# A change to a kernel

A Trainium2 kernel in Tile. Each change is traced through the code before it is run; then its result is given, and at the end why.

## The inputs

From the reference program:

~~~python
D_MODEL = 2048
BATCH = 1
SEQ = 256
DEPTH = 1
DEC_BATCH = 8
DEC_SEQ = 8
PAST_LEN = 2048
PAGE_SIZE = 128
MIX_WIDTH = D_MODEL
RET_WIDTH = MIX_WIDTH // 2
CONV_WIDTH = MIX_WIDTH - RET_WIDTH
RET_HEADS = 8
RET_DIM = RET_WIDTH // RET_HEADS
RET_CHUNK = 128
CONV_K = 3
ROPE_BASE = 10000.0
N_MEM = 256
XA_HEADS = 4
XA_DIM = D_MODEL // XA_HEADS
D_FF = -(-8 * D_MODEL // (3 * 256)) * 256
IN_COLS = 4 * RET_WIDTH + 3 * CONV_WIDTH
RMS_EPS = 1e-6
GN_EPS = 1e-5
kernel_name = "hybrid_retention_shortconv_memxattn_step"
_drawn_inputs = setup_inputs
def setup_inputs(seed: int = 0) -> dict:
    key = jax.random.key(seed)
    ks = jax.random.split(key, 24)
    f32 = jnp.float32
    def nrm(k, shape, scale=1.0):
        return jax.random.normal(k, shape, f32) * scale
    def gain(k, shape):
        return 1.0 + 0.05 * jax.random.normal(k, shape, f32)
    return {
        "x_prompt": nrm(ks[0], (BATCH, SEQ, D_MODEL)),
        "x_sample": nrm(ks[1], (DEC_BATCH, DEC_SEQ, D_MODEL)),
        "mem_prompt": nrm(ks[2], (BATCH, N_MEM, D_MODEL)),
        "state_ret": nrm(ks[3], (DEPTH, DEC_BATCH, RET_HEADS, RET_DIM, RET_DIM)),
        "state_conv": nrm(ks[4], (DEPTH, DEC_BATCH, CONV_K - 1, CONV_WIDTH)),
        "cache_mem_k": nrm(ks[5], (DEPTH, DEC_BATCH, N_MEM, XA_HEADS, XA_DIM)),
        "cache_mem_v": nrm(ks[6], (DEPTH, DEC_BATCH, N_MEM, XA_HEADS, XA_DIM)),
        "ln_mix_g": gain(ks[7], (DEPTH, D_MODEL)),
        "w_in": nrm(ks[8], (DEPTH, D_MODEL, IN_COLS), D_MODEL ** -0.5),
        "conv_w": nrm(ks[9], (DEPTH, CONV_K, CONV_WIDTH), CONV_K ** -0.5),
        "ret_gn_g": gain(ks[10], (DEPTH, RET_WIDTH)),
        "w_mix_out": nrm(ks[11], (DEPTH, MIX_WIDTH, D_MODEL), MIX_WIDTH ** -0.5),
        "ln_mem_g": gain(ks[12], (DEPTH, D_MODEL)),
        "ln_xa_g": gain(ks[13], (DEPTH, D_MODEL)),
        "w_xq": nrm(ks[14], (DEPTH, D_MODEL, D_MODEL), D_MODEL ** -0.5),
        "w_mk": nrm(ks[15], (DEPTH, D_MODEL, D_MODEL), D_MODEL ** -0.5),
        "w_mv": nrm(ks[16], (DEPTH, D_MODEL, D_MODEL), D_MODEL ** -0.5),
        "w_xo": nrm(ks[17], (DEPTH, D_MODEL, D_MODEL), D_MODEL ** -0.5),
        "ln_ffn_g": gain(ks[18], (DEPTH, D_MODEL)),
        "w_gate": nrm(ks[19], (DEPTH, D_MODEL, D_FF), D_MODEL ** -0.5),
        "w_up": nrm(ks[20], (DEPTH, D_MODEL, D_FF), D_MODEL ** -0.5),
        "w_down": nrm(ks[21], (DEPTH, D_FF, D_MODEL), D_FF ** -0.5),
        "final_g": gain(ks[22], (D_MODEL,)),
    }
def setup_inputs(seed=0):
    import zlib
    import numpy as np
    out = dict(_drawn_inputs(seed))
    spreads = {}
    factors = {'ret_gn_g': 3.284, 'ln_xa_g': 8.0, 'ln_ffn_g': 2.779}
    for name, (base, spread) in spreads.items():
        noise = np.random.default_rng([zlib.crc32(name.encode()), seed]).standard_normal(out[name].shape)
        drawn = base * np.exp(spread * noise) if base else spread * noise
        out[name] = __import__('jax').numpy.asarray(drawn.astype(out[name].dtype))
    for name, factor in factors.items():
        out[name] = (out[name] * factor).astype(out[name].dtype)
    return out
~~~

## The kernel

This version passes the check below. Parts that the changes do not touch are left out, as marked.

~~~python
from collections import deque
from contextlib import ExitStack
import numpy as np
import concourse.bass as bass
import concourse.tile as tile
from concourse import mybir
from concourse.masks import make_identity
from concourse._compat import with_exitstack
F32 = mybir.dt.float32
F32R = mybir.dt.float32r
AF = mybir.ActivationFunctionType
ALU = mybir.AluOpType
AX = mybir.AxisListType
ENG = mybir.EngineType
PSUM = bass.MemoryType.PSUM
P = 128
D = 2048
KT = D // P
TP = 256
NB, TS = 8, 8
T = TP + NB * TS
NM = 256
H, HD = 8, 128
RW = H * HD
XH, XD = 4, 512
DFF = 5632
PAST = 2048
EPS = 1e-6
GEPS = 1e-5
PADDED = 3 * P
PHASES = ((0, 8), (8, 7), (15, 7))
X_COLS = (256, 256, 512, 512, 512)
RATE_RET, RATE_XQ, RATE_KV = 0.45, 1.0, 1.0
PACE = 5
LN_MIX, LN_MEM, LN_XA, LN_FFN, LN_OUT, GN_G, CONV_W = 0, 16, 32, 48, 64, 80, 88
N_ROWS = 112
def decays():
    h = np.arange(H, dtype=np.float32)
    return np.log((1.0 - 2.0 ** (-5.0 - h)).astype(np.float32)).astype(np.float64)
def shape_constants():
    half = HD // 2
    inv = (10000.0 ** (-np.arange(half) / half)).astype(np.float32)
    pos = np.concatenate([np.arange(TP), np.tile(PAST + np.arange(TS), NB)]).astype(np.float32)
    ang = (inv[:, None] * pos[None, :]).astype(np.float64)
    cos, sin = np.cos(ang), np.sin(ang)
    rot = np.stack([np.concatenate([cos, cos]), np.concatenate([-sin, sin])], 1)
    lg = decays()
    scale = HD ** -0.5
    i = np.arange(TP)
    rel = i[None, :] - i[:, None]
    row = np.arange(P)
    b = 2 * (row // 32) + (row % 32) // TS
    t = row % TS
    real = row % 32 < 2 * TS
    rel_s = t[None, :] - t[:, None]
    live_s = real[:, None] & real[None, :] & (b[:, None] == b[None, :]) & (rel_s >= 0)
    ret = np.zeros((H, P, 772))
    for h in range(H):
        g = lg[h]
        full = np.where(rel >= 0, np.exp(np.maximum(rel, 0) * g), 0.0) * scale
        ret[h, :, 0:256] = full[0:P]
        ret[h, :, 256:384] = full[P:, P:]
        ret[h, :, 384:512] = np.where(live_s, np.exp(np.maximum(rel_s, 0) * g), 0.0) * scale
        for p in range(2):
            mine = real & (b % 2 == p)
            ret[h, :, 512 + P * p:640 + P * p] = np.where(mine, np.exp((t + 1) * g), 0.0)[None, :]
            ret[h, :, 768 + p] = np.exp((TP - 1 - P * p - row) * g) * scale
            ret[h, :, 770 + p] = np.where(mine, np.exp((TS - 1 - t) * g), 0.0) * scale
    own = np.stack([real & (b % 2 == p) for p in range(2)], 1)
    return rot.astype(np.float32), ret.astype(np.float32), own.astype(np.float32)
class Weights:
    def __init__(self, nc, raw_pool, part_pool, plan, load_ahead, split_ahead):
        self.nc, self.raw_pool, self.part_pool, self.plan = nc, raw_pool, part_pool, plan
        self.load_ahead, self.split_ahead = load_ahead, split_ahead
        self.raw, self.parts, self.subs = {}, {}, []
        for n, (w, k0, kc, c0, cc) in enumerate(plan):
            step = max(1, 512 // cc)
            for s in range(0, kc, step):
                self.subs.append((n, s, min(step, kc - s)))
        self.loaded = self.split = self.used = 0
    def load_to(self, n):
        while self.loaded < min(n, len(self.plan)):
            w, k0, kc, c0, cc = self.plan[self.loaded]
            raw = self.raw_pool.tile([P, kc, cc], F32, tag="w_raw", name=f"w_raw{self.loaded}")
            self.nc.sync.dma_start(
                out=raw,
                in_=w[k0 * P:(k0 + kc) * P, c0:c0 + cc].rearrange("(k p) c -> p k c", p=P),
            )
            self.raw[self.loaded] = raw
            self.loaded += 1
    def split_to(self, n):
        while self.split < min(n, len(self.subs)):
            c, s, kc = self.subs[self.split]
            self.load_to(c + 1 + self.load_ahead)
            cc = self.plan[c][4]
            src = self.raw[c][:, s:s + kc, :]
            hi = self.part_pool.tile([P, kc, cc], F32R, tag="w_hi", name=f"w_hi{self.split}")
            lo = self.part_pool.tile([P, kc, cc], F32R, tag="w_lo", name=f"w_lo{self.split}")
            self.nc.scalar.copy(out=hi, in_=src)
            self.nc.vector.tensor_tensor(out=lo, in0=src, in1=hi.bitcast(F32), op=ALU.subtract)
            self.parts[self.split] = (hi, lo)
            self.split += 1
    def next(self):
        n = self.used
        self.used += 1
        self.split_to(n + 1 + self.split_ahead)
        c, s, kc = self.subs[n]
        hi, lo = self.parts.pop(n)
        return self.plan[c][1] + s, kc, hi, lo
@with_exitstack
def step_kernel(ctx, tc, a, o):
    nc = tc.nc
    V, S, G, PE, DMA, OUT = nc.vector, nc.scalar, nc.gpsimd, nc.tensor, nc.sync, nc.gpsimd
    lg = decays()
    ctx.enter_context(tc.manual_schedule(engines={ENG.PE, ENG.Activation, ENG.DVE}))
    const = ctx.enter_context(tc.tile_pool(name="const", bufs=1))
    state = ctx.enter_context(tc.tile_pool(name="state", bufs=1))
    wraw = ctx.enter_context(tc.tile_pool(name="wraw", bufs=4))
    wpart = ctx.enter_context(tc.tile_pool(name="wpart", bufs=5))
    small = ctx.enter_context(tc.tile_pool(name="small", bufs=2))
    psacc = ctx.enter_context(tc.tile_pool(name="psacc", bufs=4, space=PSUM))
    psmix = ctx.enter_context(tc.tile_pool(name="psmix", bufs=4, space=PSUM))
    count = [0]
    def uid(s):
        count[0] += 1
        return f"{s}_{count[0]}"
    def acc_tile():
        return psacc.tile([P, 512], F32, tag="acc", name=uid("acc"))
    def mix_tile():
        return psmix.tile([P, 512], F32, tag="mix", name=uid("mix"))
    def mm3(out, ah, al, bh, bl, start, stop):
        PE.matmul(out, ah, bh, start=start, stop=False)
        PE.matmul(out, ah, bl, start=False, stop=False)
        PE.matmul(out, al, bh, start=False, stop=stop)
# ... lines 135 to 156 left out
    for p0, npair in PHASES:
# ... lines 158 to 160 left out
        for g in range(8):
            k, left = 2 * p0, 2 * npair
            while left:
                n = min(4, left)
                plan.append((w_down, k, n, 256 * g, 256))
                k, left = k + n, left - n
# ... lines 167 to 169 left out
    def tick(rate):
        credit[0] = min(credit[0] + rate, max(2.0, rate))
        while credit[0] >= 1.0 and background:
            try:
                next(background[0])
            except StopIteration:
                background.popleft()
            else:
                credit[0] -= 1.0
    def drain():
        while background:
            credit[0] = 1.0
            tick(0.0)
    ident = const.tile([P, P], F32, name="ident")
    make_identity(nc, ident)
    ones = const.tile([P, P], F32, name="ones")
    V.memset(ones, 1.0)
    mean_col = const.tile([P, 1], F32, name="mean_col")
    V.memset(mean_col, 1.0 / D)
    neg_half = const.tile([P, 4], F32, name="neg_half")
    V.memset(neg_half, -0.5)
    gains = const.tile([P, N_ROWS], F32, name="gains")
    x_res = state.tile([P, KT, T], F32, name="x_res")
    a_hi = state.tile([P, KT, T], F32R, name="a_hi")
    a_lo = state.tile([P, KT, T], F32R, name="a_lo")
    def gain(base, k):
        return gains[:, base + k:base + k + 1]
    def split_gain(hi, lo, src, g):
        S.activation(out=hi, in_=src, func=AF.Copy, scale=g)
        V.scalar_tensor_tensor(out=lo, in0=src, scalar=g, in1=hi.bitcast(F32), op0=ALU.mult,
                               op1=ALU.subtract)
    def split(hi, lo, src):
        S.copy(out=hi, in_=src)
        V.tensor_tensor(out=lo, in0=src, in1=hi.bitcast(F32), op=ALU.subtract)
    def inv_root(out, var, eps):
        n = var.shape[-1]
        v = small.tile([P, n], F32, tag="inv_root", name=uid("inv_root"))
        V.tensor_scalar(out=v, in0=var, scalar1=eps, scalar2=None, op0=ALU.add)
        G.tensor_tensor(out=out, in0=v, in1=neg_half[:, 0:n], op=ALU.pow)
    def across(dst, cols, scale=None):
        diags = []
        for j in range(3):
            n = min(P, T - P * j)
            diag = small.tile([P, P], F32, tag="diag", name=uid("diag"), bufs=3)
            V.tensor_scalar(out=diag[:n, :n], in0=ident[:n, :n], scalar1=cols[:n, j:j + 1],
                            scalar2=scale, op0=ALU.mult, op1=ALU.bypass if scale is None else ALU.mult)
            diags.append(diag)
        yield
        ps = mix_tile()
        for j, diag in enumerate(diags):
            n = min(P, T - P * j)
            PE.matmul(ps[:, P * j:P * j + n], ones[:n, :], diag[:n, :n], start=True, stop=True)
        S.copy(out=dst, in_=ps[:, 0:T])
    def token_stats(*sqs):
        ps = mix_tile()
        for j in range(3):
            n = min(P, T - P * j)
            for i, sq in enumerate(sqs):
                PE.matmul(ps[:n, j:j + 1], sq[:, P * j:P * j + n], mean_col, start=(i == 0),
                          stop=(i == len(sqs) - 1))
        v = small.tile([P, 3], F32, tag="tok_v", name=uid("tok_v"))
        V.memset(v[64:P, 2:3], 1.0)
        V.tensor_scalar(out=v[:, 0:2], in0=ps[:, 0:2], scalar1=EPS, scalar2=None, op0=ALU.add)
        V.tensor_scalar(out=v[0:64, 2:3], in0=ps[0:64, 2:3], scalar1=EPS, scalar2=None, op0=ALU.add)
        r = small.tile([P, 3], F32, tag="tok_r", name=uid("tok_r"))
        G.tensor_tensor(out=r, in0=v, in1=neg_half[:, 0:3], op=ALU.pow)
        return r
    def add_square(sq, x, first):
        if first:
            S.activation(out=sq, in_=x, func=AF.Square)
        else:
            t = small.tile([P, T], F32, tag="sq_t", name=uid("sq_t"), bufs=1)
            S.activation(out=t, in_=x, func=AF.Square)
            G.tensor_tensor(out=sq, in0=sq, in1=t, op=ALU.add)
    r_tab = const.tile([P, T], F32, name="r_tab")
    sq_sum = const.tile([P, T], F32, name="sq_sum")
    mixer = ExitStack()
    mixc = mixer.enter_context(tc.tile_pool(name="mixc", bufs=1))
    r_sq = mixc.tile([P, T], F32, name="r_sq")
    rot_c = mixc.tile([P, T], F32, name="rot_c")
    rot_s = mixc.tile([P, T], F32, name="rot_s")
    conv0 = mixc.tile([P, 8, 2 * NB], F32, name="conv0")
    loading = ExitStack()
    ld = loading.enter_context(tc.tile_pool(name="ld", bufs=1, side="right"))
    rot = ld.tile([P, 2, T], F32, name="rot")
    conv_buf = ld.tile([2 * NB, RW], F32, name="conv_buf")
    ssq_x = ld.tile([P, 3, len(X_COLS)], F32, name="ssq_x")
    V.memset(ssq_x, 0.0)
    rows = [ld.tile([n, P], F32, name=f"rows{i}") for i, n in enumerate((KT, N_ROWS - KT))]
    DMA.dma_start(out=rows[0], in_=a["ln_mix_g"][0].rearrange("(r c) -> r c", c=P))
    for at, name in ((LN_MEM, "ln_mem_g"), (LN_XA, "ln_xa_g"), (LN_FFN, "ln_ffn_g"),
                     (LN_OUT, "final_g"), (GN_G, "ret_gn_g")):
        src = a[name] if name == "final_g" else a[name][0]
        n = src.shape[0] // P
        OUT.dma_start(out=rows[1][at - KT:at - KT + n, :], in_=src.rearrange("(r c) -> r c", c=P))
    OUT.dma_start(out=rows[1][CONV_W - KT:N_ROWS - KT, :],
                  in_=a["conv_w"][0].rearrange("k (r c) -> (k r) c", c=P))
    x_tok = []
    def load_x():
        c0, cc = sum(X_COLS[:len(x_tok)]), X_COLS[len(x_tok)]
        x = ld.tile([P, 3, cc], F32, name=uid("x_tok"))
        DMA.dma_start(out=x[:, 0:2, :], in_=a["x_prompt"][0].rearrange("(j p) d -> p j d", p=P)
                      [:, :, c0:c0 + cc])
        DMA.dma_start(out=x[0:64, 2, :], in_=a["x_sample"].rearrange("b t d -> (b t) d")
                      [:, c0:c0 + cc])
        x_tok.append(x)
    load_x()
    ws.load_to(1)
    load_x()
    load_x()
    ws.load_to(2)
    load_x()
    ws.load_to(3)
    load_x()
    DMA.dma_start(out=rot, in_=a["rot"])
    DMA.dma_start(out=conv_buf, in_=a["state_conv"][0].rearrange("b k c -> (b k) c"))
    def put_gains(i):
        n0, n = (0, KT) if i == 0 else (KT, N_ROWS - KT)
        ps = mix_tile()
        PE.transpose(ps[:, 0:n], rows[i], ident[0:n, 0:n])
        V.tensor_copy(out=gains[:, n0:n0 + n], in_=ps[:, 0:n])
    def token_squares():
        for c, x in enumerate(x_tok):
            for j in range(3):
                n = min(P, T - P * j)
                junk = ld.tile([P, 512], F32, tag="junk", name=uid("junk"), bufs=2)
                S.activation(out=junk[:n, 0:X_COLS[c]], in_=x[:n, j, :], func=AF.Square,
                             accum_out=ssq_x[:n, j, c:c + 1])
                yield
    def token_tiles(k0):
# ... lines 300 to 303 left out
        for k in (k0, k0 + 1):
            at = P * k - c0
            ps = mix_tile()
            for j in range(3):
                n = min(P, T - P * j)
                PE.transpose(ps[:, P * j:P * j + n], x_tok[c][:n, j, at:at + P], ident[:n, :n])
            made.append(ps)
        for k, ps in zip((k0, k0 + 1), made):
            S.activation(out=a_hi[:, k, :], in_=ps[:, 0:T], func=AF.Copy, scale=gain(LN_MIX, k))
            V.scalar_tensor_tensor(out=a_lo[:, k, :], in0=ps[:, 0:T], scalar=gain(LN_MIX, k),
                                   in1=a_hi[:, k, :].bitcast(F32), op0=ALU.mult, op1=ALU.subtract)
        def keep():
            S.copy(out=x_res[:, k0, :], in_=made[0][:, 0:T])
            V.tensor_copy(out=x_res[:, k0 + 1, :], in_=made[1][:, 0:T])
        return keep
    def token_norms():
        for _ in range(3):
            yield
        s_x = ld.tile([P, 3], F32, name="s_x")
        V.tensor_reduce(out=s_x, in_=ssq_x, axis=AX.X, op=ALU.add)
        V.tensor_scalar(out=s_x, in0=s_x, scalar1=1.0 / D, scalar2=None, op0=ALU.mult)
        r_x = ld.tile([P, 3], F32, name="r_x")
# ... lines 326 to 328 left out
        V.tensor_tensor(out=rot_c, in0=rot[:, 0, :], in1=r_tab, op=ALU.mult)
        V.tensor_tensor(out=rot_s, in0=rot[:, 1, :], in1=r_tab, op=ALU.mult)
        V.tensor_tensor(out=r_sq, in0=r_tab, in1=r_tab, op=ALU.mult)
        yield
    def conv_start():
        put_gains(1)
        yield
        ps = mix_tile()
        for c in range(8):
            PE.transpose(ps[:, 16 * c:16 * c + 16], conv_buf[:, P * c:P * c + P],
                         ident[0:16, 0:16])
        V.tensor_copy(out=conv0, in_=ps[:, 0:P].rearrange("p (c n) -> p c n", n=16))
        yield
    def product(xh, xl, nk, rate, k_first=0):
        acc = [acc_tile() for _ in range(2)]
        continue_product(acc, xh, xl, nk, rate, 0, nk, k_first)
        return acc
    def continue_product(acc, xh, xl, nk, rate, k_from, k_to, k_first=0):
        done = k_from
        while done < k_to:
            k, kc, hi, lo = ws.next()
            for kk in range(kc):
                i = k - k_first + kk
                for j in range(2):
                    mm3(acc[j][:, 0:T], hi[:, kk, P * j:P * j + P], lo[:, kk, P * j:P * j + P],
                        xh[:, i, :], xl[:, i, :], i == 0, i == nk - 1)
            done += kc
            tick(rate)
    def real16(ap):
        return ap.rearrange("p (j r) -> p j r", r=32)[:, :, 0:16]
    def by16(ap):
        return ap.rearrange("p (j r) -> p j r", r=16)
    with tc.tile_pool(name="ret", bufs=2, reuse_waits="tile") as ret:
        def retention_head(h, q, k, v, sg):
            cst = ret.tile([P, 772], F32, tag="ret_c", name=uid("ret_c"), bufs=1)
            DMA.dma_start(out=cst, in_=a["ret"][h])
            s0 = ret.tile([P, NB, HD], F32, tag="s0", name=uid("s0"), bufs=1)
            DMA.dma_start(out=s0, in_=a["state_ret"][0, :, h].rearrange("b d e -> d b e"))
            ps_k, ps_v, ps_s = mix_tile(), mix_tile(), mix_tile()
            for i in range(3):
                PE.transpose(ps_k[:, P * i:P * i + P], k[:, P * i:P * i + P], ident)
            for i in range(3):
                PE.transpose(ps_v[:, P * i:P * i + P], v[:, P * i:P * i + P], ident)
            PE.matmul(ps_s[:, 0:256], k[:, 0:P], q[:, 0:256], start=True, stop=True)
            PE.matmul(ps_s[:, 256:384], k[:, P:256], q[:, P:256], start=True, stop=True)
            PE.matmul(ps_s[:, 384:512], k[:, 256:384], q[:, 256:384], start=True, stop=True)
            v_tok = ret.tile([P, 3, HD], F32, tag="v_tok", name=uid("v_tok"), bufs=1)
            S.copy(out=v_tok, in_=ps_v[:, 0:PADDED].rearrange("p (i e) -> p i e", e=HD))
            k_tok = ret.tile([P, 4, HD], F32, tag="k_tok", name=uid("k_tok"), bufs=1)
            for i in range(4):
                j = min(i, 2)
                S.activation(out=k_tok[:, i, :], in_=ps_k[:, P * j:P * j + P], func=AF.Copy,
                             scale=cst[:, 768 + i:769 + i])
            sc = ret.tile([P, 512], F32, tag="sc", name=uid("sc"), bufs=1)
            V.tensor_tensor(out=sc, in0=ps_s, in1=cst[:, 0:512], op=ALU.mult)
            qm = ret.tile([P, 2, P], F32, tag="qm", name=uid("qm"), bufs=1)
            for p in range(2):
                V.tensor_tensor(out=qm[:, p, :], in0=q[:, 256:384],
                                in1=cst[:, 512 + P * p:640 + P * p], op=ALU.mult)
            yield
            ps_o = mix_tile()
            PE.matmul(ps_o[:, 0:P], sc[:, 0:P], v_tok[:, 0, :], start=True, stop=True)
            PE.matmul(ps_o[:, P:256], sc[:, P:256], v_tok[:, 0, :], start=True, stop=False)
            PE.matmul(ps_o[:, P:256], sc[:, 256:384], v_tok[:, 1, :], start=False, stop=True)
            PE.matmul(ps_o[:, 256:384], sc[:, 384:512], v_tok[:, 2, :], start=True, stop=False,
                      skip_group_check=True)
            for p in range(2):
                for j in range(4):
                    PE.matmul(ps_o[32 * j:32 * j + 32, 256:384], qm[:, p, 32 * j:32 * j + 32],
                              s0[:, 2 * j + p, :], start=False, stop=(p == 1),
                              tile_position=(0, 32 * j), skip_group_check=True)
            st = ret.tile([P, 3, 6], F32, tag="gn_st", name=uid("gn_st"), bufs=1)
            mv = ret.tile([P, 3, 2], F32, tag="gn_mv", name=uid("gn_mv"))
# ... lines 402 to 405 left out
            rs = ret.tile([P, 3], F32, tag="gn_rs", name=uid("gn_rs"))
            inv_root(rs, mv[:, :, 1], GEPS)
            on = ret.tile([P, 3, HD], F32, tag="on", name=uid("on"), bufs=1)
            for i in range(3):
                V.tensor_scalar(out=on[:, i, :], in0=ps_o[:, P * i:P * i + P],
                                scalar1=mv[:, i, 0:1], scalar2=rs[:, i:i + 1],
                                op0=ALU.subtract, op1=ALU.mult)
            yield
            yield
            ps_p = mix_tile()
            PE.matmul(ps_p[:, 0:HD], k_tok[:, 0, :], v_tok[:, 0, :], start=True, stop=False)
            PE.matmul(ps_p[:, 0:HD], k_tok[:, 1, :], v_tok[:, 1, :], start=False, stop=True)
            sp = ret.tile([P, HD], F32, tag="sp", name=uid("sp"), bufs=1)
            S.copy(out=sp, in_=ps_p[:, 0:HD])
            OUT.dma_start(out=o["ret_p"][0, 0, h], in_=sp)
            ps_t = mix_tile()
            for i in range(3):
                PE.transpose(ps_t[:, P * i:P * i + P], on[:, i, :], ident)
            r = ret.tile([P, T], F32, tag="mixed", name=uid("mixed"))
            V.scalar_tensor_tensor(out=r[:, 0:TP], in0=ps_t[:, 0:TP], scalar=gain(GN_G, h),
                                   in1=sg[:, 0:TP], op0=ALU.mult, op1=ALU.mult)
            V.scalar_tensor_tensor(out=by16(r[:, TP:T]), in0=real16(ps_t[:, TP:PADDED]),
                                   scalar=gain(GN_G, h), in1=by16(sg[:, TP:T]), op0=ALU.mult,
                                   op1=ALU.mult)
            split(b_hi[:, h, :], b_lo[:, h, :], r)
            yield
            ps_n = [mix_tile() for _ in range(4)]
            for p in range(2):
                for j in range(4):
                    PE.matmul(ps_n[j][:, P * p:P * p + P], k_tok[32 * j:32 * j + 32, 2 + p, :],
                              v_tok[32 * j:32 * j + 32, 2, :], start=True, stop=True,
                              tile_position=(32 * j, 0))
            sn = ret.tile([P, NB, HD], F32, tag="sn", name=uid("sn"), bufs=1)
            for j in range(4):
                V.scalar_tensor_tensor(
                    out=sn[:, 2 * j:2 * j + 2, :], in0=s0[:, 2 * j:2 * j + 2, :],
                    scalar=float(np.exp(TS * lg[h])),
                    in1=ps_n[j][:, 0:256].rearrange("p (b e) -> p b e", e=HD),
                    op0=ALU.mult, op1=ALU.add)
            OUT.dma_start(out=o["ret_s"][0, :, h].rearrange("b d e -> d b e"), in_=sn)
            yield
        def rotated(acc, name):
            made, out = [], []
            for ps in acc:
                sw = ret.tile([P, T], F32, tag="sw", name=uid("sw"))
                S.copy(out=sw[0:64, :], in_=ps[64:P, 0:T])
                S.copy(out=sw[64:P, :], in_=ps[0:64, 0:T])
                t1 = ret.tile([P, T], F32, tag="t1", name=uid("t1"))
                V.tensor_tensor(out=t1, in0=ps[:, 0:T], in1=rot_c, op=ALU.mult)
                G.tensor_tensor(out=sw, in0=sw, in1=rot_s, op=ALU.mult)
                r = ret.tile([P, PADDED], F32, tag=name, name=uid(name), bufs=4)
                G.memset(r[:, TP:PADDED], 0.0)
                made.append((r, t1, sw))
                out.append(r)
            def sums():
                yield
                for r, t1, sw in made:
                    V.tensor_tensor(out=r[:, 0:TP], in0=t1[:, 0:TP], in1=sw[:, 0:TP], op=ALU.add)
                    V.tensor_tensor(out=real16(r[:, TP:PADDED]), in0=by16(t1[:, TP:T]),
                                    in1=by16(sw[:, TP:T]), op=ALU.add)
                yield
            background.appendleft(sums())
            return out
        def first_product(acc):
            ps = mix_tile()
            for _ in range(6):
                PE.matmul(ps[:, 0:P], ones, ones, start=True, stop=True)
            S.copy(out=gains[:, 0:1], in_=ones[:, 0:1])
            put_gains(0)
            ws.split_ahead = 1
# ... lines 476 to 489 left out
        for pair in range(4):
# ... lines 491 to 504 left out
            for ps in product(a_hi, a_lo, KT, RATE_RET):
                r = ret.tile([P, PADDED], F32, tag="v", name=uid("v"), bufs=4)
# ... lines 507 to 511 left out
            for ps in product(a_hi, a_lo, KT, RATE_RET):
                r = ret.tile([P, T], F32, tag="sg", name=uid("sg"), bufs=4)
# ... lines 514 to 517 left out
            if pair == 0:
                loading.close()
                hold_b = ctx.enter_context(tc.tile_pool(name="hold_b", bufs=1, side="right",
                                                        reuse_waits="tile"))
                b_hi = hold_b.tile([P, KT, T], F32R, name="b_hi")
                b_lo = hold_b.tile([P, KT, T], F32R, name="b_lo")
# ... lines 524 to 527 left out
        def tail_of(c, u):
            ends = ret.tile([P, 18], F32, tag="ends", name=uid("ends"))
# ... lines 530 to 536 left out
            tail = ret.tile([18, P], F32, tag="tail", name=uid("tail"))
# ... lines 538 to 543 left out
        def taps(c, u, us, r):
            rs = r[:, TP:T].rearrange("p (b t) -> p b t", t=TS)
            for n in range(3):
                w = gain(CONV_W, 8 * n + c)
                for dst, src in ((r[:, 0:TP], u[:, n:n + TP]), (rs, us[:, :, n:n + TS])):
                    if n == 0:
                        V.tensor_scalar(out=dst, in0=src, scalar1=w, scalar2=None, op0=ALU.mult)
                    else:
                        V.scalar_tensor_tensor(out=dst, in0=src, scalar=w, in1=dst, op0=ALU.mult,
                                               op1=ALU.add)
            V.tensor_tensor(out=r, in0=r, in1=r_tab, op=ALU.mult)
            yield
        for pair in range(4):
            cg = []
            for ps in product(a_hi, a_lo, KT, 1.0):
                r = ret.tile([P, T], F32, tag="sg", name=uid("cg"), bufs=4)
# ... lines 560 to 562 left out
            for i, ps in enumerate(product(a_hi, a_lo, KT, 1.0)):
                c = 2 * pair + i
                u = ret.tile([P, n_u], F32, tag="u", name=uid("u"))
# ... lines 566 to 569 left out
                V.tensor_tensor(out=u[:, 2:2 + TP], in0=ps[:, 0:TP], in1=cg[i][:, 0:TP],
                                op=ALU.mult)
                V.tensor_tensor(out=us[:, :, 2:TS + 2],
                                in0=ps[:, TP:T].rearrange("p (b t) -> p b t", t=TS),
                                in1=cg[i][:, TP:T].rearrange("p (b t) -> p b t", t=TS),
                                op=ALU.mult)
                r = ret.tile([P, T], F32, tag="q", name=uid("cv"), bufs=4)
# ... lines 577 to 579 left out
            for i, ps in enumerate(product(a_hi, a_lo, KT, 1.0)):
                r = ret.tile([P, T], F32, tag="mixed", name=uid("mixed"))
# ... lines 582 to 585 left out
    def residual(g, acc, base, hi, lo):
        for i, ps in enumerate(acc):
            m = 2 * g + i
            V.tensor_tensor(out=x_res[:, m, :], in0=x_res[:, m, :], in1=ps[:, 0:T], op=ALU.add)
            if base is not None:
                split_gain(hi[:, m, :], lo[:, m, :], x_res[:, m, :], gain(base, m))
                add_square(sq_sum, x_res[:, m, :], m == 0)
    def norm_table(scale=None):
        for _ in range(3):
            yield
        r = token_stats(sq_sum)
        for _ in range(2):
            yield
        yield from across(r_tab, r, scale)
        yield
    for g in range(8):
        residual(g, product(b_hi, b_lo, KT, 0.25), LN_XA, a_hi, a_lo)
    background.append(norm_table(XD ** -0.5))
    with tc.tile_pool(name="att", bufs=1, reuse_waits="tile") as att:
        q_p = att.tile([P, KT, TP], F32, name="q_p")
        q_s = att.tile([P, KT, 80], F32, name="q_s")
        G.memset(q_s[:, :, 64:80], 0.0)
        pts = att.tile([P, 2, 2, P], F32, name="pts")
        r_mem = att.tile([P, 2], F32, name="r_mem")
        ssq_mem = att.tile([P, 2, 4], F32, name="ssq_mem")
# ... lines 611 to 614 left out
        def kv_tile():
            return att.tile([P, 1024], F32, tag="kt", name=uid("kt"), bufs=4)
        def misc_tile():
            return att.tile([P, 512], F32, tag="misc", name=uid("misc"), bufs=2)
        mem_tok = []
        for half in range(2):
            for j in range(2):
                t = kv_tile()
                DMA.dma_start(out=t, in_=a["mem_prompt"][0, P * j:P * j + P,
                                                         1024 * half:1024 * half + 1024])
                mem_tok.append(t)
        own = att.tile([P, 2], F32, name="own")
        DMA.dma_start(out=own, in_=a["own"])
        G.memset(pts, 0.0)
        def memory_tiles():
            for _ in range(3):
                fetch_keys()
            for c in range(8):
                half, at = c // 4, 256 * (c % 4)
                ps = mix_tile()
                for i in range(2):
                    for j in range(2):
                        PE.transpose(ps[:, 256 * i + P * j:256 * i + P * j + P],
                                     mem_tok[2 * half + j][:, at + P * i:at + P * i + P], ident)
                for i in range(2):
                    k = 2 * c + i
                    split_gain(mem_hi[:, k, :], mem_lo[:, k, :], ps[:, 256 * i:256 * i + 256],
                               gain(LN_MEM, k))
                yield
                j, at = c % 4 // 2, 512 * (c % 2)
                S.activation(out=misc_tile(), in_=mem_tok[2 * half + j][:, at:at + 512],
                             func=AF.Square, accum_out=ssq_mem[:, j, 2 * half + c % 2:2 * half + c % 2 + 1])
                yield
            s_mem = att.tile([P, 2], F32, name="s_mem")
            V.tensor_reduce(out=s_mem, in_=ssq_mem, axis=AX.X, op=ALU.add)
            V.tensor_scalar(out=s_mem, in0=s_mem, scalar1=1.0 / D, scalar2=None, op0=ALU.mult)
            inv_root(r_mem, s_mem, EPS)
            yield
        key_order = deque((h, 2 * j + p) for h in range(XH) for p in range(2) for j in range(4))
        keys = deque()
        def fetch_keys():
            if not key_order:
                return
            h, b = key_order.popleft()
            src = a["cache_mem_k"][0, b, :, h]
            t = att.tile([P, 8, P], F32, tag="keys", name=uid("keys"), bufs=3)
            for i in range(4):
                DMA.dma_start(out=t[32 * i:32 * i + 32],
                              in_=src[:, P * i:P * i + P].rearrange("(n q) d -> q n d", q=32))
            keys.append(t)
        def load_values(h, p):
            tiles = []
            for j in range(4):
                t = kv_tile().rearrange("p (n d) -> p n d", d=XD)
                DMA.dma_start(out=t, in_=a["cache_mem_v"][0, 2 * j + p, :, h]
                              .rearrange("(n p) d -> p n d", p=P))
                tiles.append(t)
            return tiles
        def transposes(kv):
            ps = mix_tile()
            for d in range(2):
                for n in range(2):
                    PE.transpose(ps[:, NM * d + P * n:NM * d + P * n + P],
                                 kv[:, n, P * d:P * d + P], ident)
            return ps
        def exponents(ps, tag):
            sv = ps.rearrange("p (t n) -> p t n", n=NM)
            mx = att.tile([P, 2], F32, tag="mx" + tag, name=uid("mx"))
            V.tensor_reduce(out=mx, in_=sv, axis=AX.X, op=ALU.max, negate=True)
            e = misc_tile().rearrange("p (t n) -> p t n", n=NM)
            sm = att.tile([P, 2], F32, tag="sm" + tag, name=uid("sm"))
            for i in range(2):
                S.activation(out=e[:, i, :], in_=sv[:, i, :], func=AF.Exp, bias=mx[:, i:i + 1],
                             scale=1.0, accum_out=sm[:, i:i + 1])
            rc = att.tile([P, 2], F32, tag="rc" + tag, name=uid("rc"))
            V.reciprocal(out=rc, in_=sm)
            return e, rc
        def part(ap, r, p):
            return ap.rearrange("p (j r) -> p j r", r=r)[:, :, 8 * p:8 * p + 8]
        def sample_head(h):
            ss = mix_tile()
            for p in range(2):
                kts = []
# ... lines 698 to 705 left out
                for d in range(4):
                    for j in range(4):
                        PE.matmul(ss[32 * j:32 * j + 32, NM * p:NM * p + NM]
                                  .rearrange("q (n c) -> q n c", c=32),
                                  q_s[:, 4 * h + d, 16 * j:16 * j + 32], kts[j][:, :, d, :],
                                  start=(d == 0), stop=(d == 3), tile_position=(0, 32 * j),
                                  skip_group_check=True)
            vs = load_values(h, 0)
            e, rc = exponents(ss, "s")
            V.tensor_tensor(out=rc, in0=rc, in1=own, op=ALU.mult)
            V.tensor_scalar(out=e[:, 0, :], in0=e[:, 0, :], scalar1=rc[:, 0:1], scalar2=None,
                            op0=ALU.mult)
            V.scalar_tensor_tensor(out=e[:, 0, :], in0=e[:, 1, :], scalar=rc[:, 1:2],
                                   in1=e[:, 0, :], op0=ALU.mult, op1=ALU.add)
            for _ in range(3):
                yield
            ps = mix_tile()
            for n in range(2):
                PE.transpose(ps[:, P * n:P * n + P], e[:, 0, P * n:P * n + P], ident)
            for p in range(2):
                for n in range(2):
                    V.tensor_copy(out=part(pts[:, n, p, :], 32, p),
                                  in_=part(ps[:, P * n:P * n + P], 32, p))
            for _ in range(2):
                yield
            os = mix_tile()
            for p in range(2):
                for n in range(2):
                    for j in range(4):
                        PE.matmul(os[32 * j:32 * j + 32, :], pts[:, n, p, 32 * j:32 * j + 32],
                                  vs[j][:, n, :], start=(p == 0 and n == 0),
                                  stop=(p == 1 and n == 1), tile_position=(0, 32 * j),
                                  skip_group_check=True)
                if p == 0:
                    vs = load_values(h, 1)
                    for _ in range(PACE):
                        yield
            osb = misc_tile()
            S.copy(out=osb, in_=os)
            yield
            if xq_done:
# ... lines 747 to 750 left out
        def sample_outputs(h, osb):
            ps = mix_tile()
            for d in range(4):
                PE.transpose(ps[:, P * d:P * d + P], osb[:, P * d:P * d + P], ident)
            for d in range(4):
                m = 4 * h + d
                split(by16(a_hi[:, m, TP:T]), by16(a_lo[:, m, TP:T]),
                      real16(ps[:, P * d:P * d + P]))
            yield
        prompt_pt = {}
        def prompt_scores(h, kp):
# ... lines 762 to 788 left out
            pt = [att.tile([P, 2, TP], F32R, tag=f"pt{i}", name=uid("pt")) for i in range(2)]
# ... lines 790 to 829 left out
        for h in range(XH):
            if h > 1:
                background.append(sample_head(h))
            for dst, prompt_part in ((o["mk"], prompt_scores), (o["mv"], prompt_values)):
# ... lines 834 to 840 left out
                kv = att.tile([P, 2, XD], F32, tag="kv", name=uid("kv"), bufs=1)
# ... lines 842 to 855 left out
    with tc.tile_pool(name="ffn", bufs=2, reuse_waits="tile") as ffn:
        y = ffn.tile([P, 3, D], F32, name="y", bufs=1)
        for n, (p0, npair) in enumerate(PHASES):
            last = n == len(PHASES) - 1
            for pair in range(npair):
                gate = []
                for ps in product(b_hi, b_lo, KT, 1.0):
                    g = ffn.tile([P, T], F32, tag="gate", name=uid("gate"), bufs=4)
                    V.tensor_tensor(out=g, in0=ps[:, 0:T], in1=r_tab, op=ALU.mult)
                    s = ffn.tile([P, T], F32, tag="silu", name=uid("silu"), bufs=4)
# ... lines 866 to 872 left out
            for g in range(8):
# ... lines 874 to 878 left out
                xg = [ffn.tile([P, T], F32, tag="xg", name=uid("xg")) for _ in ms]
# ... lines 880 to 882 left out
                for m in ms:
                    if g < 7:
                        add_square(sq_sum, x_res[:, m, :], m == 0)
                    else:
                        t = ffn.tile([P, T], F32, tag="gate", name=uid("sq"), bufs=4)
                        S.activation(out=t, in_=x_res[:, m, :], func=AF.Square)
                        sqs.append(t)
                def out_tiles(ms=ms, xg=xg):
                    for _ in range(2):
                        yield
                    for m, t in zip(ms, xg):
                        ps = mix_tile()
                        for j in range(3):
                            n = min(P, T - P * j)
                            PE.transpose(ps[:n, P * j:P * j + P], t[:, P * j:P * j + n], ident)
                        V.tensor_copy(out=y[:, 0:2, P * m:P * m + P],
                                      in_=ps[:, 0:256].rearrange("p (j d) -> p j d", d=P))
                        S.copy(out=y[0:64, 2, P * m:P * m + P], in_=ps[0:64, 256:384])
                        yield
# ... lines 902 to 914 left out
_INS = ["x_prompt", "x_sample", "mem_prompt", "state_ret", "state_conv", "cache_mem_k",
# ... lines 916 to 918 left out
_OUTS = [
# ... lines 920 to 923 left out
def kernel(**inputs):
# ... lines 925 to 930 left out
    for name, v in given.items():
        arrays[f"in_{name}_dram"] = v
        ins[name] = nc.dram_tensor(f"in_{name}_dram", v.shape, mybir.dt.from_np(v.dtype),
                                   kind="ExternalInput").ap()
    for name, shape in _OUTS:
        outs[name] = nc.dram_tensor(f"out_{name}_dram", shape, F32, kind="ExternalOutput").ap()
# ... lines 937 to 941 left out
~~~

## The check

Each version is built for the chip and then run in the instruction-level simulator with its race detector on. The run must end, and the outputs must be finite and agree with the reference within bounds. A version can fail by a data race, a semaphore race, a deadlock, NaN or inf, wrong values, a read of memory that it has not written, or a refusal by the build. The simulator fills memory that was never written with NaN and refuses most reads of bytes that still belong to an earlier tile. Tile gives a tile its slot at its first write; tiles of one tag take their slots in the order in which the code first writes them, while other ready work may be reordered; a deadlock over slots is found when the kernel is built.

## Change 1, to the kernel above

~~~diff
--- before.py
+++ after.py
@@ -30,7 +30,7 @@
 PADDED = 3 * P
 PHASES = ((0, 8), (8, 7), (15, 7))
 X_COLS = (256, 256, 512, 512, 512)
-RATE_RET, RATE_XQ, RATE_KV = 0.45, 1.0, 1.0
+RATE_RET, RATE_XQ, RATE_KV = 0.5, 1.0, 1.0
 PACE = 5
 LN_MIX, LN_MEM, LN_XA, LN_FFN, LN_OUT, GN_G, CONV_W = 0, 16, 32, 48, 64, 80, 88
 N_ROWS = 112
@@ -54,7 +54,7 @@
     real = row % 32 < 2 * TS
     rel_s = t[None, :] - t[:, None]
     live_s = real[:, None] & real[None, :] & (b[:, None] == b[None, :]) & (rel_s >= 0)
-    ret = np.zeros((H, P, 772))
+    ret = np.zeros((H, P, 771))
     for h in range(H):
         g = lg[h]
         full = np.where(rel >= 0, np.exp(np.maximum(rel, 0) * g), 0.0) * scale
@@ -65,8 +65,9 @@
             mine = real & (b % 2 == p)
             ret[h, :, 512 + P * p:640 + P * p] = np.where(mine, np.exp((t + 1) * g), 0.0)[None, :]
             ret[h, :, 768 + p] = np.exp((TP - 1 - P * p - row) * g) * scale
-            ret[h, :, 770 + p] = np.where(mine, np.exp((TS - 1 - t) * g), 0.0) * scale
-    own = np.stack([real & (b % 2 == p) for p in range(2)], 1)
+        ret[h, :, 770] = np.exp((TS - 1 - t) * g) * scale
+    own = np.stack([real & (b % 2 == p) for p in range(2)]
+                   + [(row % 32 // TS == n) & (row < 96) for n in range(4)], 1)
     return rot.astype(np.float32), ret.astype(np.float32), own.astype(np.float32)
 class Weights:
     def __init__(self, nc, raw_pool, part_pool, plan, load_ahead, split_ahead):
@@ -189,6 +190,7 @@
     neg_half = const.tile([P, 4], F32, name="neg_half")
     V.memset(neg_half, -0.5)
     gains = const.tile([P, N_ROWS], F32, name="gains")
+    own = const.tile([P, 6], F32, name="own")
     x_res = state.tile([P, KT, T], F32, name="x_res")
     a_hi = state.tile([P, KT, T], F32R, name="a_hi")
     a_lo = state.tile([P, KT, T], F32R, name="a_lo")
@@ -282,6 +284,7 @@
     ws.load_to(3)
     load_x()
     DMA.dma_start(out=rot, in_=a["rot"])
+    OUT.dma_start(out=own, in_=a["own"])
     DMA.dma_start(out=conv_buf, in_=a["state_conv"][0].rearrange("b k c -> (b k) c"))
     def put_gains(i):
         n0, n = (0, KT) if i == 0 else (KT, N_ROWS - KT)
@@ -359,26 +362,47 @@
     def by16(ap):
         return ap.rearrange("p (j r) -> p j r", r=16)
     with tc.tile_pool(name="ret", bufs=2, reuse_waits="tile") as ret:
+        def stacked(x, name):
+            t = ret.tile([P, 2, P], F32, tag=name, name=uid(name), bufs=1)
+            x = x[:, TP:PADDED].rearrange("p (j r) -> p j r", r=32)[:, :, 0:16]
+            for g in range(2):
+                G.tensor_copy(out=t[:, g, :].rearrange("p (c j r) -> p c j r", c=4, r=16),
+                              in_=x[:, 2 * g:2 * g + 2, :].unsqueeze(1).to_broadcast([P, 4, 2, 16]))
+            return t
         def retention_head(h, q, k, v, sg):
-            cst = ret.tile([P, 772], F32, tag="ret_c", name=uid("ret_c"), bufs=1)
+            cst = ret.tile([P, 771], F32, tag="ret_c", name=uid("ret_c"), bufs=1)
             DMA.dma_start(out=cst, in_=a["ret"][h])
             s0 = ret.tile([P, NB, HD], F32, tag="s0", name=uid("s0"), bufs=1)
             DMA.dma_start(out=s0, in_=a["state_ret"][0, :, h].rearrange("b d e -> d b e"))
-            ps_k, ps_v, ps_s = mix_tile(), mix_tile(), mix_tile()
-            for i in range(3):
+            k4, v4 = stacked(k, "k4"), stacked(v, "v4")
+            yield
+            ps_k, ps_v, ps_s, ps_w = [mix_tile() for _ in range(4)]
+            for i in range(2):
                 PE.transpose(ps_k[:, P * i:P * i + P], k[:, P * i:P * i + P], ident)
+                PE.transpose(ps_k[:, 256 + P * i:384 + P * i], k4[:, i, :], ident)
             for i in range(3):
                 PE.transpose(ps_v[:, P * i:P * i + P], v[:, P * i:P * i + P], ident)
+            for i in range(2):
+                PE.transpose(ps_w[:, P * i:P * i + P], v4[:, i, :], ident)
             PE.matmul(ps_s[:, 0:256], k[:, 0:P], q[:, 0:256], start=True, stop=True)
             PE.matmul(ps_s[:, 256:384], k[:, P:256], q[:, P:256], start=True, stop=True)
             PE.matmul(ps_s[:, 384:512], k[:, 256:384], q[:, 256:384], start=True, stop=True)
             v_tok = ret.tile([P, 3, HD], F32, tag="v_tok", name=uid("v_tok"), bufs=1)
             S.copy(out=v_tok, in_=ps_v[:, 0:PADDED].rearrange("p (i e) -> p i e", e=HD))
-            k_tok = ret.tile([P, 4, HD], F32, tag="k_tok", name=uid("k_tok"), bufs=1)
-            for i in range(4):
-                j = min(i, 2)
-                S.activation(out=k_tok[:, i, :], in_=ps_k[:, P * j:P * j + P], func=AF.Copy,
+            k_tok = ret.tile([P, 2, HD], F32, tag="k_tok", name=uid("k_tok"), bufs=1)
+            for i in range(2):
+                S.activation(out=k_tok[:, i, :], in_=ps_k[:, P * i:P * i + P], func=AF.Copy,
                              scale=cst[:, 768 + i:769 + i])
+            k_st = ret.tile([P, 2, HD], F32R, tag="k_st", name=uid("k_st"), bufs=1)
+            v_st = ret.tile([P, 2, HD], F32R, tag="v_st", name=uid("v_st"), bufs=1)
+            kw, vw = (t.rearrange("p (g d) -> p g d", d=HD) for t in (ps_k[:, 256:512], ps_w[:, 0:256]))
+            dec = cst[:, 770:771]
+            S.activation(out=k_st, in_=kw, func=AF.Copy, scale=dec)
+            S.copy(out=v_st, in_=vw)
+            V.scalar_tensor_tensor(out=k_st[64:96], in0=kw[64:96], scalar=dec[64:96],
+                                   in1=k_st[64:96].bitcast(F32), op0=ALU.mult, op1=ALU.subtract)
+            V.tensor_tensor(out=v_st[32:64], in0=vw[32:64], in1=v_st[32:64].bitcast(F32),
+                            op=ALU.subtract)
             sc = ret.tile([P, 512], F32, tag="sc", name=uid("sc"), bufs=1)
             V.tensor_tensor(out=sc, in0=ps_s, in1=cst[:, 0:512], op=ALU.mult)
             qm = ret.tile([P, 2, P], F32, tag="qm", name=uid("qm"), bufs=1)
@@ -428,20 +452,22 @@
                                    scalar=gain(GN_G, h), in1=by16(sg[:, TP:T]), op0=ALU.mult,
                                    op1=ALU.mult)
             split(b_hi[:, h, :], b_lo[:, h, :], r)
-            yield
-            ps_n = [mix_tile() for _ in range(4)]
-            for p in range(2):
-                for j in range(4):
-                    PE.matmul(ps_n[j][:, P * p:P * p + P], k_tok[32 * j:32 * j + 32, 2 + p, :],
-                              v_tok[32 * j:32 * j + 32, 2, :], start=True, stop=True,
-                              tile_position=(32 * j, 0))
+            v_own = []
+            for g in range(2):
+                t = ret.tile([P, 4, HD], F32R, tag="v_own", name=uid("v_own"))
+                V.tensor_tensor(out=t, in0=v_st.bitcast(F32)[:, g:g + 1, :].to_broadcast([P, 4, HD]),
+                                in1=own[:, 2:6].unsqueeze(2).to_broadcast([P, 4, HD]), op=ALU.mult)
+                v_own.append(t)
+            yield
             sn = ret.tile([P, NB, HD], F32, tag="sn", name=uid("sn"), bufs=1)
-            for j in range(4):
-                V.scalar_tensor_tensor(
-                    out=sn[:, 2 * j:2 * j + 2, :], in0=s0[:, 2 * j:2 * j + 2, :],
-                    scalar=float(np.exp(TS * lg[h])),
-                    in1=ps_n[j][:, 0:256].rearrange("p (b e) -> p b e", e=HD),
-                    op0=ALU.mult, op1=ALU.add)
+            for g in range(2):
+                ps_n = mix_tile()
+                PE.matmul(ps_n, k_st[:, g, :], v_own[g].rearrange("p n e -> p (n e)"), start=True,
+                          stop=True)
+                V.scalar_tensor_tensor(out=sn[:, 4 * g:4 * g + 4, :], in0=s0[:, 4 * g:4 * g + 4, :],
+                                       scalar=float(np.exp(TS * lg[h])),
+                                       in1=ps_n.rearrange("p (n e) -> p n e", e=HD), op0=ALU.mult,
+                                       op1=ALU.add)
             OUT.dma_start(out=o["ret_s"][0, :, h].rearrange("b d e -> d b e"), in_=sn)
             yield
         def rotated(acc, name):
@@ -623,8 +649,6 @@
                 DMA.dma_start(out=t, in_=a["mem_prompt"][0, P * j:P * j + P,
                                                          1024 * half:1024 * half + 1024])
                 mem_tok.append(t)
-        own = att.tile([P, 2], F32, name="own")
-        DMA.dma_start(out=own, in_=a["own"])
         G.memset(pts, 0.0)
         def memory_tiles():
             for _ in range(3):
@@ -712,7 +736,7 @@
                                   skip_group_check=True)
             vs = load_values(h, 0)
             e, rc = exponents(ss, "s")
-            V.tensor_tensor(out=rc, in0=rc, in1=own, op=ALU.mult)
+            V.tensor_tensor(out=rc, in0=rc, in1=own[:, 0:2], op=ALU.mult)
             V.tensor_scalar(out=e[:, 0, :], in0=e[:, 0, :], scalar1=rc[:, 0:1], scalar2=None,
                             op0=ALU.mult)
             V.scalar_tensor_tensor(out=e[:, 0, :], in0=e[:, 1, :], scalar=rc[:, 1:2],
~~~

### Trace

1. Hunks in order.
 - `RATE_RET` goes from 0.45 to 0.5.
 - Table `ret` goes from 772 to 771 columns; column 770 is one unmasked decay. `own` grows from 2 to 6 columns.
 - `own` becomes a `const` tile [P, 6], loaded on the GpSimd queue. The `att` tile and its load go.
 - `stacked` adds tags `k4` and `v4` ([P, 2, 128], one buffer each). `retention_head` gains a yield, a fourth mix tile `ps_w`, and tags `k_st` and `v_st`; `k_tok` shrinks to two rows.
 - `v_own` ([P, 4, 128] F32R, two buffers) is added. Eight tiled matmuls into four banks become two full matmuls, each into a 512-column mix tile.
 - `sample_head` reads `own[:, 0:2]`.

2. Does the stacked layout name the right batch? `stacked` writes column 32c + 16j + r of group g from source block 2g + j. After the transpose that column is a partition. For partition 0: c=0, j=0, r=0, batch 4g, t=0. For 45: c=1, j=0, r=13, batch 4g+1, t=5. For 127: c=3, j=1, r=15, batch 4g+3, t=7. `row % 32 // TS` gives n = 0, 1, 3 and `row % TS` gives the same t. The output slice `sn[:, 4 * g:4 * g + 4, :]` is ordered by n. The mapping holds.

3. Does the three-part product come out? Rows 0-31 carry k high times v high. Rows 32-63 carry k high times v low, since `v_st[32:64]` becomes `vw - hi`. Rows 64-95 carry k low, since `k_st[64:96]` becomes `kw*dec - hi`, times v high. Rows 96-127 are finite and `(row < 96)` zeroes them. The sum is `mm3`'s sum. Multiplying an already rounded value by 0 or 1 adds no error. Values close.

4. Are the operands legal? Each correction has one PSUM input and one SBUF tensor, starting at partition 64 or 32 on every side. The PSUM page of the Trainium skill allows VectorE one PSUM tensor input, and there is one. GpSimd's copies read SBUF `k` and `v` only. Both new matmul operands are F32R, written as F32R, and the 512 fp32 output columns equal one bank. Legal as printed.

5. Who writes the bytes first? Each `stacked` column is covered: 4·2·16 = 128. The pads of `k` are not read there. `k` is filled by `sums()`, placed at the front of `background`; the head's first trip read `k` before as well, and `sums()` comes ahead of it there. `own` is loaded in the preamble, and `a["own"]` takes its DRAM shape from the array where `given` holds it; the filling of `given` is left out. No unwritten read is printed.

6. Do the yields still fit the rate? A 2-chunk `ws.next()` gives 8 ticks per product, so 32 per pair, or 16 credits at 0.5. Two heads now take 6 yields each and two `sums()` take 2 each: 16. Trip by trip: product q runs head 0 trips 1-4; product k runs `sums` twice and trips 5-6; product v runs `sums` twice and head 1 trips 1-2; product sg runs trips 3-6. The heads finish before pair n+2 writes its four-buffer tags. The exact budget closes.

7. Can four mix tiles in one trip jam four buffers? First writes on TensorE are `ps_k`, `ps_v`, `ps_w`, `ps_s`. Their evacuations follow in the same trip, and `ps_o` comes after the yield. Earlier tiles were evacuated in earlier trips. The two `ps_n` tiles need fewer than the former four. The removed tiled matmuls took only their own waits with them. No cycle.

8. Is there room? Growth in `ret`: `k4` 1024, `v4` 1024, `k_st` 1024, `v_st` 1024, `v_own` 2·2048 = 4096, `k_tok` −1024; 7168 bytes. `ret_c` pads to 3104 either way. `own` adds 32 in `const`. Total +7200.

9. The sum, per partition, with tiles padded to 32 bytes.
 - `const`: 512+512+32+32+448+32+1280+1280 = 4128.
 - `state`: 3·20480 = 61440.
 - `wraw`: 4·4096 = 16384 from the printed w_down chunks; `wpart`: 2·5·2048 = 20480.
 - `small`: 64+1536+64+64+1280 = 3008. `mixc`: 3·1280+512 = 4352.
 - `hold_b`: 2·20480 = 40960, open together with `ret` from pair 0 onward.
 - `ret`: ret_c 3104, s0 4096, v_tok 1536, k_tok 1024, sc 2048, qm 1024, statistics 96+64+64, on 1536, sp 512, mixed 2560, sn 4096, sw 2560, t1 2560, q, k and v 18432, sg 5120, ends 192, tail 1024, u 2·1376 (338 columns inferred from its slices), new tags 8192. Sum 62592.
 Total 4128+61440+16384+20480+3008+4352+40960+62592 = 213344.

10. Against what limit? The Trainium skill's SBUF page gives 224 KiB active less 16 KiB of descriptor scratch, about 208 KiB. With `ret` and `hold_b` open, the version before needed 206144 and left about 6,700. The change adds 7200, so the printed tiles exceed the limit by a few hundred bytes. Without the padding the sum is 212976, about the limit itself, so the finding leans on padding and on a scratch size that the left-out part of `kernel` does not contradict. Further hidden tags can only add.

11. Does anything offset this? `att` loses its `own`, but `att` opens after `ret` closes. `ld` (about 36 KiB) is gone when `hold_b` opens. Nothing printed frees bytes while `ret` and `hold_b` are both open.

12. Weighing: layout, arithmetic, ordering, mix slots and yield budget all close. The one open fault is space, met at the build ahead of any run, on a margin of a few hundred bytes. The forecast is a refusal by the build for lack of SBUF, held with moderate confidence because the margin is thin.

Verdict before the run: the build refuses it (chance of passing: 42 in 100).

### Result

The version was refused by the build.

~~~text
ValueError: Not enough space for pool "hold_b" with 40 kb per partition, max_allocated=0 in MemoryType.SB. There was 39.5 kb per partition left
  Pool allocated at kernel.py:546
  line 962, in kernel: step_kernel(tc, ins, outs)
~~~

## Trying a fix

Steps 8 to 10 found this: `hold_b` needs its 40 kb while `ret` is open, and 39.5 kb is left, about half a kilobyte short. One 1024-byte tag can go; `v4` can take the slot of `qm`, whose shape is equal and whose life begins after it.

~~~diff
--- before.py
+++ after.py
@@ -375,5 +375,5 @@
             s0 = ret.tile([P, NB, HD], F32, tag="s0", name=uid("s0"), bufs=1)
             DMA.dma_start(out=s0, in_=a["state_ret"][0, :, h].rearrange("b d e -> d b e"))
-            k4, v4 = stacked(k, "k4"), stacked(v, "v4")
+            k4, v4 = stacked(k, "k4"), stacked(v, "qm")
             yield
             ps_k, ps_v, ps_s, ps_w = [mix_tile() for _ in range(4)]
~~~

Dropping tag `v4` frees 1024 bytes, above the roughly 512 missing even if the message rounds. The new wait is `qm` on the transposes of `v4`, issued earlier in the same trip and already awaited through `ps_w`; the next head's `v4` waits for matmuls of an earlier trip. No cycle follows. Left are a later pool meeting the 32 bytes that `own` adds to `const`, and numerics or yield timing never yet run. Chance of passing: 85 in 100.

The patched version passed the check.

The build now finds room, and the run ends with outputs within bounds; the patched version was not run on a chip. The patch cures the fault for the check: one 1024-byte tag is gone, with every computation kept. It gives up the freedom to fill the next head's `v4` while `qm` is still being read. By the same reading `k4` could share the tag of `k_tok`, of equal size, but that was not run. How many bytes remain free was not shown.

## Why change 1 failed

Pools open together must fit in one partition, each tag counted with its buffers and padding. `loading.close()` comes before `hold_b` opens, but `ret` stays open, so `ld` gives room back and `ret` does not. The Trainium skill's SBUF page gives 224 KiB less 16 KiB of descriptor scratch. Before the change, the tags of `ret` took 7168 bytes less, which left room for `b_hi` and `b_lo`.

On a chip. The build refuses this version, so no program exists and nothing reaches a chip.

The trace in hindsight. Steps 8 to 10 decided it and hold on a recount: growth of 7200 bytes, a sum of 213344 against about 208 KiB. The message puts the shortage at about 512 bytes if 39.5 kb is exact; the message names no limit. The refusal does not settle step 10's doubt about padding: unpadded, the printed sum is itself about 208 KiB. Step 9 infers the 338 columns of `u` and the chunk size of `wraw`, and step 6 assumes an order of products q, k, v, sg, all partly in left-out lines. The patched version keeps `RATE_RET` at 0.5 and the six yields of a head, and it passed, so the layout, the arithmetic and the yields of steps 2, 3 and 6 held in this check.

To carry over. When a change adds tags or bytes to a pool, add up all the pools that are open at the same time, in bytes with padding and each tag's buffer count, including the pool default, and compare the sum with the usable bytes of a partition.
